# A change to a kernel

A Trainium2 kernel in raw Bass. Each change is traced through the code before it is run; then its result is given, and at the end why.

## The inputs

From the reference program:

~~~python
D_MODEL = 1024
BATCH = 1
SEQ = 256
DEPTH = 1
CHUNK = 64
Q_BLOCK = 128
TOKEN_BLOCK = 128
EPS = 1e-6
SB_HEADS = 8
SB_HEAD_DIM = 64
SB_WIDTH = SB_HEADS * SB_HEAD_DIM
MLA_HEADS = 8
MLA_NOPE_DIM = 64
MLA_ROPE_DIM = 32
MLA_QK_DIM = MLA_NOPE_DIM + MLA_ROPE_DIM
MLA_V_DIM = 64
MLA_Q_RANK = 384
MLA_KV_RANK = 256
MLA_WIDTH = MLA_HEADS * MLA_V_DIM
ROPE_THETA = 10000.0
MIX_WIDTH = SB_WIDTH + MLA_WIDTH
IN_SPLITS = (SB_WIDTH, 2 * SB_WIDTH, 3 * SB_WIDTH,
             3 * SB_WIDTH + MLA_Q_RANK,
             3 * SB_WIDTH + MLA_Q_RANK + MLA_KV_RANK)
IN_PROJ_WIDTH = 3 * SB_WIDTH + MLA_Q_RANK + MLA_KV_RANK + MLA_ROPE_DIM
PEER_HEADS = 8
PEER_N_KEYS = 128
PEER_N_EXPERTS = PEER_N_KEYS * PEER_N_KEYS
PEER_KEY_DIM = 256
PEER_HALF_DIM = PEER_KEY_DIM // 2
PEER_TOPK = 16
DEPTH_2 = 2
GRID_W = 64
CTX_LEN = 256
FOURIER_WIDTH = D_MODEL // 4
FOURIER_GROUPS = 4
FOURIER_GROUP_DIM = FOURIER_WIDTH // FOURIER_GROUPS
DIFF_WIDTH = D_MODEL - FOURIER_WIDTH
def setup_inputs(seed=0):
    out = dict(first_inputs(seed))
    for name, value in second_inputs(seed + 1).items():
        if name != "x":
            out[name + "_2"] = value
    return out
def setup_inputs(seed=0):
    import zlib
    import numpy as np
    out = dict(_drawn_inputs(seed))
    spreads = {}
    factors = {'cq_norm': 5.559,
     'ckv_norm': 3.715,
     'q_norm': 4.879,
     'k_norm': 4.94,
     'sb_out_norm': 4.996,
     'mla_out_norm': 5.003,
     'ffn_norm': 8.0,
     'peer_w_q': 4.932,
     'peer_sub_keys': 4.917,
     'peer_u': 5.431,
     'peer_v': 4.919,
     'mix_norm_g_2': 2.792,
     'ev_lambda_q2_2': 8.0,
     'ev_lambda_k2_2': 8.0,
     'ev_subln_g_2': 25.98,
     'od_pw1_b_2': 43.292,
     'od_dw_b_2': 34.499,
     'od_ln_g_2': 91.336,
     'od_ln_b_2': 200.0,
     'od_pw2_b_2': 156.907,
     'ada_b_2': 3.474,
     'ffn_norm_g_2': 8.0,
     'ev_lambda_q1_2': 6.025,
     'ev_lambda_k1_2': 3.77}
    for name, (base, spread) in spreads.items():
        noise = np.random.default_rng([zlib.crc32(name.encode()), seed]).standard_normal(out[name].shape)
        drawn = base * np.exp(spread * noise) if base else spread * noise
        out[name] = __import__('jax').numpy.asarray(drawn.astype(out[name].dtype))
    for name, factor in factors.items():
        out[name] = (out[name] * factor).astype(out[name].dtype)
    return out
~~~

## The kernel

This version passes the check below. Parts that the changes do not touch are left out, as marked.

~~~python
from contextlib import ExitStack
import numpy as np
import concourse.bass as bass
from concourse import mybir
ALU = mybir.AluOpType
ACT = mybir.ActivationFunctionType
F32 = mybir.dt.float32
F32R = mybir.dt.float32r
I32 = mybir.dt.int32
U32 = mybir.dt.uint32
AX = mybir.AxisListType
P = 128
T = 256
TB = T // P
D = 1024
KC = D // P
EPS = 1e-6
H1 = 8
SBD = 64
# ... lines 20 to 24 left out
H2, VD = 6, 128
S2 = 2 * T
# ... lines 27 to 30 left out
PE_CONV = (3, 4, 5, 6, 7)
# ... lines 32 to 37 left out
NB = 4
LAMBDA_INIT = 0.2
FF_PEEL, FF_UNROLL, FF_LOOPS = 3, 4, 4
GB = 4
# ... lines 42 to 47 left out
def plan_tiles():
# ... lines 49 to 57 left out
    t += [("eo", c) for c in range(8)]
    for layer in range(2):
        if layer:
            t += [("pw1", c) for c in range(16)] + [("pw2", c) for c in range(8)]
        for f in range(NF):
            t += [("a", layer, f), ("b", layer, f)]
            if f:
                t.append(("d", layer, f - 1))
        t.append(("d", layer, NF - 1))
    return t
def attention_rounds():
    for i in range(H1 + 4):
# ... lines 70 to 82 stand in the diff
        order += [("rep", c)] + ([("pw1", c + 3)] if c + 3 < KC else [])
        if c > PE_CONV[0]:
            order.append(("conv", c - 1))
    return order + [("rep", PE_CONV[-1]), ("conv", PE_CONV[-2]), ("mean", 0), ("conv", PE_CONV[-1])]
def plan_groups():
    uq, ukv = ([(what, tb, hf) for hf in range(2) for tb in range(TB)] for what in ("uq", "ukv"))
    g = [("lam",), ("norm", 0), ("in", 6), ("in", 7), ("in", 8), ("norm", 1), ("in", 0), ("norm", 2)]
    g += uq + [("in", 1)] + ukv + [("in", 2), ("in", 3), ("in", 4), ("in", 5)]
    for i, new, one, two_, three, four in attention_rounds():
        if three is not None:
            g.append(("pT", three))
        if new is not None:
            g.append(("z", new))
        if one is not None:
            g.append(("t", one))
        if new is not None:
            g.append(("qkT", new))
        if one is not None:
            g.append(("s", one))
        if i == H1 + 3:
            g.append(("norm", 3))
    g += [("norm", 4)] + [("wo", c) for c in range(4)]
    g += [("norm", 5)] + [("pq", c) for c in range(8)]
    g += [("ss", tb, q) for tb in range(TB) for q in range(4)]
    g += [("u", c) for c in range(UT // 2)]
    g += [("rt", 0), ("rt", 1)]
    g += [("u", c) for c in range(UT // 2, UT)]
    g += [("g", c) for c in range(T // GB)]
    g += [("vt", q) for q in range(4)]
    g += [("norm", 6), ("q", 2), ("f", 0), ("norm", 7)]
    g += [("fy", 0), ("fy", 1), ("fz", 0), ("fw", 0)]
# ... lines 114 to 125 stand in the diff
    g += [(what, c) for what, c in conv_order() if what != "rep" and (what, c) not in (("pw1", 0), ("pw1", 1))]
    g += [("norm", 10)] + [("pw2", c) for c in range(4)]
    g.append(("norm", 11))
    g += [(x, 1, f) for f in range(NF) for x in ("fa", "fb")]
    g.append(("norm", 12))
    return g
TILES = plan_tiles()
GROUPS = plan_groups()
TILE_NO = {name: n for n, name in enumerate(TILES)}
GROUP_NO = {name: n for n, name in enumerate(GROUPS)}
# ... lines 136 to 180 left out
def build(nc, d):
    with ExitStack() as ctx:
        def sb(name, shape, dt=F32):
            return ctx.enter_context(nc.sbuf_tensor(name, shape, dt))
        def sem(name):
            return ctx.enter_context(nc.semaphore(name))
# ... lines 187 to 209 left out
        small = sb("small", [P, 64])
# ... lines 211 to 214 left out
        acc = [ctx.enter_context(nc.psum_tensor(f"acc{i}", [P, 512], F32)) for i in range(4)]
# ... lines 216 to 219 left out
        ident, ones, iota = con("ident"), con("ones"), con("iota")
# ... lines 221 to 272 left out
        a3_spec = ([("cst2", c2n), ("ctx", 2048), ("hc", 2048), ("kall", H2 * S2), ("vall", 4 * H2 * VD),
                  ("qf", H2 * T), ("rot", H2 * T), ("fT", 2 * T), ("Y", TB * 512), ("ZT", 2 * T),
                  ("E0", 2 * S2), ("E1", 2 * S2), ("aT", 4 * T), ("oT", H2 * T), ("osq", H2 * T),
                  ("orn", H2 * T), ("mix2", 2048), ("fs", 2 * T), ("fg", 2 * T)])
        a3, a3_at = cut(a3_spec), offsets(a3_spec)[0]
        hch, hcl = (nc.alloc_sbuf_tensor_at(name, [P, KC, T], F32R, offset=arena_at + 4 * a3_at[place][0])
                    for name, place in (("hch", "ctx"), ("hcl", "osq")))
        c2 = {k: a3["cst2"][:, a:b] for k, (a, b) in c2o.items()}
        ctxT = a3["ctx"].rearrange("p (c t) -> p c t", t=T)
        hc = a3["hc"].rearrange("p (c t) -> p c t", t=T)
        kall = a3["kall"].rearrange("p (h s) -> p h s", h=H2)
        vall = a3["vall"].rearrange("p (s n) -> p s n", s=4)
        qf = a3["qf"].rearrange("p (h t) -> p h t", h=H2)
        rot = a3["rot"].rearrange("p (h t) -> p h t", h=H2)
# ... lines 287 to 294 stand in the diff
        fg = a3["fg"].rearrange("p (b t) -> p b t", b=2)
        a4 = cut([("up", KC * UPW), ("cv", 2048), ("cv2", 2048), ("xc", 2048), ("sig", 512),
                  ("diag", len(PE_CONV) * TAPG * P), ("rep", 2 * 4 * REPW)], base=c2n + 4096)
        upad = a4["up"].rearrange("p (c n) -> p c n", c=KC)
        cv = a4["cv"].rearrange("p (c t) -> p c t", t=T)
        cv2 = a4["cv2"].rearrange("p (c t) -> p c t", t=T)
# ... lines 301 to 347 left out
        rows_copied = sem("rows_copied")
        columns_made = sem("columns_made")
        ada_ready = sem("ada_ready")
        x_added = sem("x_added")
        v_by_act, v_by_dve = sem("v_by_act"), sem("v_by_dve")
        rotated = sem("rotated")
# ... lines 354 to 362 stand in the diff
        final = sem("final")
        o_done, o_moved = sem("o_done"), sem("o_moved")
        mo_done, mo_moved = sem("mo_done"), sem("mo_moved")
        latent_weights = sem("latent_weights")
        gates = sem("gates")
        padded = sem("padded")
# ... lines 369 to 397 left out
        def full(eng, name):
            b = GROUP_NO[name] % NB
            if name in LAST_TILE:
                used(eng, LAST_TILE[name])
            else:
                eng.wait_ge(bank_full[b], bank_fills(name))
            return psr[b]
        def drains(ins, name):
            return ins.then_inc(bank_drained[GROUP_NO[name] % NB], 1)
        def drained(eng, name):
            b, u = use(GROUP_NO[name], NB)
            eng.wait_ge(bank_drained[b], u + 1)
# ... lines 410 to 417 left out
            def do(self, ins):
                ins.then_inc(self.s, 1)
                self.n += 1
                self.eng.wait_ge(self.s, self.n)
# ... lines 422 to 488 left out
        def _(pe):
            mm = nc.tensor.matmul
            g_at = [0]
            def bank(name):
                assert GROUPS[g_at[0]] == name, (GROUPS[g_at[0]], name)
                b, u = use(g_at[0], NB)
                g_at[0] += 1
                if u:
                    pe.wait_ge(bank_drained[b], u)
                return psr[b]
            def fills(ins, name):
                ins.then_inc(bank_full[GROUP_NO[name] % NB], 1)
# ... lines 501 to 504 left out
            def norm(k, n, src=None):
                ps = bank(("norm", k))
                assert n == NORM_CHUNKS[k]
                for c in range(n):
                    if c % 2 == 0:
                        pe.wait_ge(squares, squares_before(k) + c // 2 + 1)
                    last = mm(ps[:, 0:T], ones, sq[:, c * T:(c + 1) * T], start=(c == 0), stop=(c == n - 1))
                fills(last, ("norm", k))
            def raw_product(n, out, width, start=True, sums=None, turn=0):
# ... lines 514 to 517 left out
                for k in range(KC):
                    if sums is not None and k % 2 == 0:
                        pe.wait_ge(squares, squares_before(sums) + k // 2 + 1)
                        for c in (k, k + 1):
                            last = mm(ps[:, 0:T], ones, sq[:, c * T:(c + 1) * T], start=(c == 0), stop=(c == KC - 1),
                                      skip_group_check=True)
# ... lines 524 to 531 left out
                for k in range(KC):
                    last = mm(out[:, 0:cols], wl[:, b, k * P:(k + 1) * P], raw_h[:, k, 0:cols], start=False, stop=True,
                              skip_group_check=True)
# ... lines 535 to 608 left out
            def columns(pair):
                pe.wait_ge(rows_copied, pair + 1)
                for m in range(2):
                    n = 4 * pair + 2 * m
                    last = mm(acc[0][:, n:n + 2], rows[:, pair % 2, m * P:(m + 1) * P], con("sel"), start=True, stop=True,
                              skip_group_check=True)
# ... lines 615 to 660 left out
            def log_sums(hd):
                ps = bank(("t", hd))
                pe.wait_ge(fails, hd + 1)
# ... lines 664 to 671 left out
            for i, new, one, two_, three, four in attention_rounds():
# ... lines 673 to 708 left out
                if four is not None:
# ... lines 710 to 712 left out
                    outputs(acc[3], lambda tb: vt[:, tb, four, :], two["PT"][:, four % 2, :], four).then_inc(mo_done, 1)
# ... lines 714 to 773 left out
            def expert_out(it=None, first=False):
                for j in range(KC):
# ... lines 776 to 779 left out
                    def products(act_part, weights, start=False, stop=False):
                        for tb in range(TB):
                            for half in range(2):
                                last = mm(acc[2 * tb + half][:, :], act_part[:, j, tb * P:(tb + 1) * P],
                                          weights[:, w, half * 512:(half + 1) * 512], start=start, stop=stop,
                                          skip_group_check=True)
# ... lines 786 to 837 left out
            banks = [(what, parts, bank((what, "B"))) for what, parts in (("v2", h_parts), ("vc", hc_parts))]
            split_tokens([TILE_NO["ev", m] for m in range(2)], 256,
                         [(ps[:, tb * T:(tb + 1) * T], what, parts, tb) for what, parts, ps in banks for tb in range(TB)])
            split_tokens([TILE_NO["ev", 2 + m] for m in range(4)], 512,
                         [(acc[2 * s + tb][:, :], (s, tb), parts, tb) for s, parts in enumerate((hc_parts, h_parts))
                          for tb in range(TB)])
            pe.wait_ge(rotated, 2)
            for what, i in diff_order():
                hd, tb = i // 2, i % 2
                if what == "s2":
                    for c in range(2):
                        ps = bank(("s2", i, c))
# ... lines 850 to 876 stand in the diff
                fills(features(ps, "eo", c, mix2), ("eo", c))
            def ffn(layer):
                per = 3 * FF_UNROLL
                def up(what, f, it, turn=None):
                    n = TILE_NO[what, layer, f]
                    b, ub = use(GROUP_NO["f" + what, layer, f], NB)
                    pe.wait_ge(bank_drained[b], at(it, 2 * FF_UNROLL, lambda g: g // NB, GROUP_NO["f" + what, layer, f]))
                    if f < 2 and it is None:
                        raw_product(n, psr[b], T + 2, sums=(8, 11)[layer] if (what, f) == ("a", 0) else None, turn=(2, 4)[layer])
# ... lines 886 to 915 left out
            def packed_conv(c):
# ... lines 917 to 919 left out
                for k in range(TAPG):
                    for b in range(4):
                        last = mm(ps[32 * b:32 * b + 32, 0:T], diag[:, n, k, 32 * b:32 * b + 32],
                                  rep[:, n % 2, b, 4 * k:4 * k + T], start=(k == 0), stop=(k == TAPG - 1),
                                  skip_group_check=True)
# ... lines 925 to 954 left out
        def _(act):
            st = Steps(act, act_step)
            A = nc.scalar.activation
            def norm(k, src, n, waits, prev=None, piece_ready=None, gain=None, shift=None, first=None, first_at=0, second_at=2):
                for s, v in waits:
                    if v is None:
                        drained(act, s)
                    else:
                        act.wait_ge(s, v)
                if shift is not None:
                    A(raw_h[:, :, T:T + 1], shift.unsqueeze(2), ACT.Copy).then_inc(shift_high, 1)
                if prev is not None:
                    full(act, prev)
                for q in range((n + 1) // 2):
                    if first is not None and q == first_at:
                        split_high(first)
                    if first is not None and q == second_at:
                        split_high(first + 1)
                    if piece_ready:
                        piece_ready(q)
                    c0, c1 = 2 * q, min(2 * q + 2, n)
                    A(sq[:, c0 * T:c1 * T], src[:, c0:c1, :], ACT.Square).then_inc(squares, 1)
                    if gain is not None:
                        for c in (c0, c0 + 1):
                            ins = A(raw_h[:, c, 0:T], src[:, c, :], ACT.Copy, scale=gain[:, c:c + 1])
                        ins.then_inc(raw_high, 1)
            def added(n, step=1):
                return lambda q: act.wait_ge(x_added, n + step * (q + 1))
            def rootof(k):
                drained(act, ("norm", k))
                A(rms[:, :], ms[:, :], ACT.Sqrt).then_inc(root, 1)
# ... lines 986 to 994 left out
            drains(A(small[:, 2:4], ps[:, 0:2], ACT.Exp), ("lam",))
# ... lines 996 to 1004 left out
            def mod(layer, part):
                a = 48 * layer + 8 * part
                return ada[:, a:a + 8, 0]
# ... lines 1008 to 1011 left out
            def latent_ready(what):
                for hf in range(2):
                    for tb in range(TB):
# ... lines 1015 to 1022 left out
                        drains(ins, (what, tb, hf))
            def head_roots(n):
                act.wait_ge(head_ms, n + 1)
                A(small[:, 24 + 16 * n:40 + 16 * n], small[:, 8:24], ACT.Sqrt).then_inc(head_root, 1)
# ... lines 1027 to 1035 left out
            for c in IN_ORDER:
# ... lines 1037 to 1056 left out
                drains(ins, ("in", c))
# ... lines 1058 to 1074 left out
            for i, new, one, two_, three, four in attention_rounds():
                if two_ is not None:
                    drained(act, ("t", two_))
                    A(two["dd"][:, two_ % 2, :], two["la"][:, two_ % 2, :], ACT.Exp).then_inc(weights_in, 1)
# ... lines 1079 to 1089 left out
                    drains(ins, ("s", two_))
                if three is not None:
# ... lines 1092 to 1094 left out
                    drains(A(two["PT"][:, three % 2, :], ps[:, 0:ATT], ACT.Copy), ("pT", three))
# ... lines 1096 to 1105 left out
                if new is not None:
                    ps = full(act, ("qkT", new))
                    drains(A(qkT[0:QKD, new, :], ps[0:QKD, :], ACT.Copy), ("qkT", new))
                if three is not None and three % 2:
                    act.wait_ge(o_done, three + 1)
                    A(sbT[:, three // 2, :], acc[1][:, 0:T], ACT.Copy).then_inc(o_moved, 1)
# ... lines 1112 to 1115 left out
                if four is not None and four % 2:
                    act.wait_ge(mo_done, four + 1)
                    A(mlaT[:, four // 2, :], acc[3][:, 0:T], ACT.Copy).then_inc(mo_moved, 1)
# ... lines 1119 to 1122 left out
            norm(5, x[:, :, :], KC, [], prev=("norm", 4), piece_ready=lambda q: drained(act, ("wo", q)),
# ... lines 1124 to 1130 left out
            for c in range(2, 8):
                highs_after(("pq", 2 * c), ("pq", 2 * c + 1))
                ps = full(act, ("pq", c))
                drains(A(qT[:, 2 * c:2 * c + 2, :], ps[:, :], ACT.Copy), ("pq", c))
            split_high(TILE_NO["u", 0])
            split_high(TILE_NO["u", 1])
            for tb in range(TB):
                for q in range(4):
                    ps = full(act, ("ss", tb, q))
                    drains(A(sc[:, tb, 4 * q:4 * q + 4, :], ps[:, :].rearrange("p (m n) -> p m n", n=NKEY), ACT.Copy),
                           ("ss", tb, q))
            g0, t0 = GROUP_NO["u", 0], TILE_NO["u", 0]
            def activate(it=None, last=0):
                for i in range(NB):
# ... lines 1145 to 1151 left out
                    part = arena[:, at_:at_ + 512] if it is None else arena[:, bass.ds(at_, 512)]
                    A(part, psr[b][:, :], ACT.Gelu).then_inc(bank_drained[b], 1)
            turns = UT // NB
            for tb, (lo, hi) in enumerate(((0, 3), (3, turns // 2))):
# ... lines 1156 to 1158 left out
                A(r_b[:, :, :], r_b[:, :, :], ACT.Exp).then_inc(router_exp, 1)
            for n in range(2):
                ps = full(act, ("rt", n))
                A(rT[:, 3, n * P:(n + 1) * P], ps[:, 2 * P:3 * P], ACT.Copy, scale=-1.0)
                drains(A(rT[:, 0:3, n * P:(n + 1) * P], ps[:, 0:3 * P].rearrange("p (q t) -> p q t", q=3), ACT.Copy),
# ... lines 1164 to 1167 left out
            def weigh(g_no):
# ... lines 1169 to 1172 left out
                A(row, iota, ACT.Abs, scale=-1.0, bias=rT[:, 0, t:t + 1]).then_inc(distances, 1)
                act.wait_ge(distances, g_no + 1)
                A(row, row, ACT.Relu, scale=rT[:, 3, t:t + 1], bias=rT[:, 2, t:t + 1]).then_inc(rows_by_act, 1)
# ... lines 1176 to 1184 left out
            def c_highs(j, it=None):
                a = j * T if it is None else it * (KC * T) + j * T
                part = arena[:, a:a + T] if it is None else arena[:, bass.ds(a, T)]
                A(hh[:, j % KC, :], part, ACT.Copy).then_inc(c_high, 1)
# ... lines 1189 to 1204 left out
            for half in range(2):
                A(vtok[:, half, :], acc[half][:, :], ACT.Copy).then_inc(v_by_act, 1)
            norm(6, x[:, :, :], KC, [], prev=("g", T // GB - 1), piece_ready=lambda q: drained(act, ("vt", q)),
# ... lines 1208 to 1214 left out
            for c in range(1, 3):
                if c == 2:
                    highs_after(("eq", 2 * c), ("eq", 2 * c + 1))
                    ps = full(act, ("q", c))
                    drains(A(qf[:, 2 * c:2 * c + 2, :], ps[:, :].rearrange("p (h t) -> p h t", h=2), ACT.Copy), ("q", c))
# ... lines 1220 to 1223 left out
            drains(A(fT[:, :, :], ps[:, :].rearrange("p (h t) -> p h t", h=2), ACT.Copy), ("f", 0))
            rootof(7)
            for tb in range(TB):
                ps = full(act, ("fy", tb))
                drains(A(Y[:, tb, :], ps[:, :], ACT.Copy), ("fy", tb))
# ... lines 1229 to 1231 left out
            drains(A(ZT[:, :, :], ps[:, :].rearrange("p (h t) -> p h t", h=2), ACT.Copy), ("fz", 0))
            ps = full(act, ("fw", 0))
            drains(A(mix2[:, 6:8, :], ps[:, :].rearrange("p (h t) -> p h t", h=2), ACT.Copy), ("fw", 0))
            for c in range(3):
                highs_after(("ek", 2 * c), ("ek", 2 * c + 1))
                ps = full(act, ("k", c))
                drains(A(kall[:, 2 * c:2 * c + 2, T:S2], ps[:, :].rearrange("p (h t) -> p h t", h=2), ACT.Copy), ("k", c))
                ps = full(act, ("kc", c))
                drains(A(kall[:, 2 * c:2 * c + 2, 0:T], ps[:, :].rearrange("p (h t) -> p h t", h=2), ACT.Copy), ("kc", c))
            highs_after(("ev", 0), ("ev", 1))
            for what, s in (("v2", 2), ("vc", 0)):
                ps = full(act, (what, "B"))
                drains(A(vall[:, s:s + 2, 512:768], ps[:, :].rearrange("p (b n) -> p b n", b=2), ACT.Copy), (what, "B"))
            highs_after(("ev", 2), ("ev", 3))
# ... lines 1246 to 1281 stand in the diff
                    n = TILE_NO[name] + 2
                    if n <= TILE_NO["d", layer, NF - 1]:
                        split_high(n, it, per)
                def step(f, it=None):
                    b = GROUP_NO["fa", layer, f] % NB
                    raw = f < 2 and it is None
                    if raw:
                        turn, shift = (3, 5)[layer], mod(layer, 3)
# ... lines 1290 to 1292 left out
                        A(fs[:, f, :], fs[:, f, :], ACT.Silu, bias=small[:, 8 + f:9 + f]).then_inc(silued_raw, 1)
# ... lines 1294 to 1297 left out
                        A(fgh[:, f, :], fg[:, f, :], ACT.Copy).then_inc(fg_high, 1)
# ... lines 1299 to 1307 left out
                    A(fs[:, f % 2, :], psr[b][:, 0:T], ACT.Silu).then_inc(bank_drained[b], 1)
                    ahead(("b", layer, f), it)
                    q = NF * layer + f + 1
                    act.wait_ge(gated, q if it is None else it * FF_UNROLL + q)
                    if f >= 2:
                        used(act, TILE_NO["d", layer, f - 2], it, per)
                    A(fgh[:, f % 2, :], fg[:, f % 2, :], ACT.Copy).then_inc(fg_high, 1)
# ... lines 1315 to 1321 stand in the diff
            norm(9, x[:, :, :], KC, [], prev=("norm", 8), piece_ready=added(0, 2),
                 gain=gsc[:, 3, :], shift=mod(1, 0), first=TILE_NO["pw1", 0])
            rootof(9)
            for q in range(3):
                highs_after(("pw1", q))
                h_highs(4, mod(1, 0), (q,))
            h_highs(4, mod(1, 0), (3,))
            highs_after(("pw1", 3))
            pb = par("pw1_b")
            def gate_of(c):
                if c >= 2:
                    highs_after(("pw1", 2 * c), ("pw1", 2 * c + 1))
                if c < 2:
                    act.wait_ge(rescaled, c + 1)
                    A(csig[:, c, :], csig[:, c, :], ACT.Sigmoid, bias=small[:, 10 + c:11 + c]).then_inc(gates, 1)
# ... lines 1337 to 1343 left out
            def replicas(c):
# ... lines 1345 to 1347 left out
                for b in range(4):
                    act.wait_ge(rep_made, 4 * n + b + 1)
                    A(rep[:, n % 2, b, :], acc[b][:, 0:REPW], ACT.Copy).then_inc(rep_moved, 1)
            for what, c in conv_order():
# ... lines 1352 to 1355 left out
                elif what == "conv":
                    ps = full(act, ("conv", c))
                    drains(A(cv[:, c, :], ps[:, 0:T], ACT.Identity, bias=par("dw_b")[:, c:c + 1]), ("conv", c))
            norm(10, xc[:, :, :], KC, [], prev=("norm", 9), piece_ready=lambda q: act.wait_ge(centred, q + 1))
# ... lines 1360 to 1373 left out
        def _(dve):
            V = nc.vector
            st = Steps(dve, dve_step)
            TT, TS, STT = V.tensor_tensor, V.tensor_scalar, V.scalar_tensor_tensor
            def norm(k, n=D):
                ps = full(dve, ("norm", k))
                drains(TS(ms[:, :], ps[:, 0:T], 1.0 / n, EPS, ALU.mult, ALU.add), ("norm", k))
                dve.wait_ge(root, k + 1)
                st.do(V.reciprocal(rinv[:, :], rms[:, :]))
# ... lines 1383 to 1387 left out
            def normalise(turn, gain, shift=None, between={}):
                def piece(q):
# ... lines 1390 to 1393 left out
                def low(q):
                    dve.wait_ge(h_high, 4 * turn + q + 1)
                    if shift is None:
                        part = slice(2 * q, 2 * q + 2)
# ... lines 1398 to 1418 left out
            def shift_low(turn, shift):
                dve.wait_ge(shift_high, turn)
                TT(raw_h[:, :, T + 1:T + 2], shift.unsqueeze(2), raw_h[:, :, T:T + 1], ALU.subtract)
# ... lines 1422 to 1435 left out
            def mod(layer, part, col=0):
                a = 48 * layer + 8 * part
                return ada[:, a:a + 8, col]
            dve.wait_ge(small_loaded, 48)
            lam = par("lambdas")
            TT(small[0:64, 0:2], lam[0:64, 0:4:2], lam[0:64, 1:4:2], ALU.mult).then_inc(lam_in, 1)
# ... lines 1442 to 1449 left out
            subln = small[:, 6:7]
# ... lines 1451 to 1473 left out
            for n, (src, gname) in enumerate(((qt, "q_norm"), (kt, "k_norm"))):
                what = ("uq", "ukv")[n]
                for tb in range(TB):
                    for hf in range(2):
                        drained(dve, (what, tb, hf))
# ... lines 1479 to 1486 left out
                TS(hm, hm, 1.0 / QKD, EPS, ALU.mult, ALU.add).then_inc(head_ms, 1)
# ... lines 1488 to 1492 left out
                sn, cs = (sc_[:, q, :, :].unsqueeze(2).broadcast_to([P, TB, H1, 16]) for q in range(2))
# ... lines 1494 to 1498 left out
                TT(x2, rm[:, 2, :, :, :], rm[:, 3, :, :, :], ALU.add).then_inc(qk_ready, 1)
            for i, new, one, two_, three, four in attention_rounds():
                if two_ is not None:
# ... lines 1502 to 1510 left out
                    TS(e[:, P:ATT], e[:, P:ATT], sm(b, 7), None, ALU.mult).then_inc(probs, 1)
# ... lines 1512 to 1515 left out
                if new is not None:
# ... lines 1517 to 1523 left out
                    drains(TT(two["dd"][:, b, :], ps[:, 0:ATT], sp_, ALU.subtract), ("z", new))
                if one is not None:
# ... lines 1526 to 1530 left out
                    TS(stat[:, b, 2:4], stat[:, b, 0:2], -QKD ** -0.5, None, ALU.mult).then_inc(neg_max, 1)
# ... lines 1532 to 1535 left out
            for c in range(4):
                ps = full(dve, ("wo", c))
                xs = x[:, 2 * c:2 * c + 2, :]
                drains(TT(xs, ps[:, :].rearrange("p (c t) -> p c t", c=2), xs, ALU.add), ("wo", c))
# ... lines 1540 to 1548 left out
            for c in range(2):
                ps = full(dve, ("pq", c))
                drains(TT(qT[:, 2 * c:2 * c + 2, :], ps[:, :].rearrange("p (c t) -> p c t", c=2),
# ... lines 1552 to 1569 left out
            for tb in range(TB):
# ... lines 1571 to 1594 left out
                TT(r_out[:, tb, 2, :].rearrange("p (h k) -> p h k", h=PH), r_b[:, :, :],
                   small[:, 48:56].unsqueeze(2).broadcast_to([P, PH, TOPK]), ALU.mult).then_inc(routed, 1)
            def modulations():
                dve.wait_ge(columns_made, NADA // 2)
                ada_b = par("ada_b")
                TT(ada[:, :, :], acc[0][:, 0:2 * NADA].rearrange("p (n c) -> p n c", c=2),
                   ada_b.unsqueeze(2).broadcast_to([P, NADA, 2]), ALU.add).then_inc(ada_ready, 1)
# ... lines 1602 to 1612 left out
            def rows_of(t, b):
                TS(oneA[:, b, 0, :], iota, rT[:, 0, bass.ds(t, 1)], rT[:, 2, bass.ds(t, 1)], ALU.is_equal, ALU.mult)
                TT(oneB[:, b, :, :], iota.unsqueeze(1).broadcast_to([P, GB, P]),
                   rT[:, 1, bass.ds(t, GB)].unsqueeze(2).broadcast_to([P, GB, P]), ALU.is_equal).then_inc(rows_by_dve, 1)
            def onto(it, i):
                b = (GROUP_NO["g", 0] + i) % NB
                dve.wait_ge(bank_full[b], it + bank_fills(("g", i)))
                part = act_out[:, :, bass.ds(it * (NB * GB) + i * GB, GB)]
# ... lines 1621 to 1636 left out
            def c_lows(j, it=None):
                a = j * T if it is None else it * (KC * T) + j * T
                part = arena[:, a:a + T] if it is None else arena[:, bass.ds(a, T)]
                dve.wait_ge(c_high, j + 1 if it is None else it * KC + (j + 1))
                TT(hl[:, j % KC, :], part, hh[:, j % KC, :], ALU.subtract).then_inc(c_low, 1)
# ... lines 1642 to 1656 left out
            for half in range(2):
                V.tensor_copy(vtok[:, 2 + half, :], acc[2 + half][:, :]).then_inc(v_by_dve, 1)
            shift_low(1, mod(0, 0))
            for q in range(4):
                ps = full(dve, ("vt", q))
                xs = x[:, 2 * q:2 * q + 2, :]
                drains(TT(xs, ps[:, :].rearrange("p (c t) -> p c t", c=2), xs, ALU.add), ("vt", q))
# ... lines 1664 to 1680 left out
            for n in range(2):
# ... lines 1682 to 1691 left out
                ins = TT(src, src, rot[:, :, :], ALU.add)
                ins.then_inc(rotated, 1)
                dve.wait_ge(rotated, n + 1)
            for i in range(2 * H2 + 1):
                if i < 2 * H2:
                    b = i % 2
                    for c in range(2):
                        ps = full(dve, ("s2", i, c))
                        ins = V.reduce_max(sm(b, c), ps[:, :], AX.X)
                    st.do(ins)
                    TS(stat[:, b, 2:4], stat[:, b, 0:2], -SBD ** -0.5, None, ALU.mult).then_inc(neg_max2, 1)
                if i >= 1:
                    n = i - 1
                    b = n % 2
                    drained(dve, ("s2", n, 0))
# ... lines 1707 to 1727 stand in the diff
                    f = 2 * c + m
                    ins = STT(out=x[:, f, :], in0=ps[:, m * T:(m + 1) * T], scalar=mod(0, 2)[:, f:f + 1],
                              in1=x[:, f, :], op0=ALU.mult, op1=ALU.add)
                drains(ins, ("eo", c))
                drained(dve, ("eo", c))
                if c:
# ... lines 1734 to 1737 left out
            def ffn(layer):
                per = 3 * FF_UNROLL
                def rescale_a(f):
# ... lines 1741 to 1743 left out
                    drains(TT(fs[:, f, :], psr[b][:, 0:T], rinv[:, :], ALU.mult), ("fa", layer, f))
                def step(f, it=None):
# ... lines 1746 to 1750 left out
                    if f < 2 and it is None:
                        def rescale_b():
                            used(dve, TILE_NO["b", layer, f])
                            raw_shift(small[:, 10 + f:11 + f], psr[bb])
                            drains(TT(fg[:, f, :], psr[bb][:, 0:T], rinv[:, :], ALU.mult), ("fb", layer, f))
                        def gate():
                            drained(dve, ("fb", layer, f))
                            dve.wait_ge(silued_raw, 2 * layer + f + 1)
                            STT(out=fg[:, f, :], in0=fg[:, f, :], scalar=small[:, 10 + f:11 + f], in1=fs[:, f, :],
                                op0=ALU.add, op1=ALU.mult).then_inc(gated, 1)
                        def gated_low():
                            dve.wait_ge(fg_high, q)
                            TT(fgl[:, f, :], fg[:, f, :], fgh[:, f, :], ALU.subtract).then_inc(fg_low, 1)
# ... lines 1764 to 1778 left out
                    TT(fg[:, f % 2, :], psr[bb][:, 0:T], fs[:, f % 2, :], ALU.mult).then_inc(bank_drained[bb], 1)
# ... lines 1780 to 1782 left out
                    TT(fgl[:, f % 2, :], fg[:, f % 2, :], fgh[:, f % 2, :], ALU.subtract).then_inc(fg_low, 1)
# ... lines 1784 to 1806 left out
            def gate(c):
                if c < 2:
# ... lines 1809 to 1812 left out
                    TT(csig[:, c, :], acc[2 * c + 1][:, 0:T], rinv[:, :], ALU.mult).then_inc(rescaled, 1)
# ... lines 1814 to 1821 left out
                drains(STT(out=upad[:, c, PADL:PADL + T], in0=ps[:, 0:T], scalar=pb[:, 2 * c:2 * c + 1],
                           in1=csig[:, c % 2, :], op0=ALU.add, op1=ALU.mult), ("pw1", c))
            chunks = range(PE_CONV[0])
            def convolve(k0, k1):
                n = len(chunks)
                with dve.Fori(k0, k1) as k:
                    for i, c in enumerate(chunks):
                        dve.wait_ge(dve_step, k * n + (st.n + i - k0 * n - n + 1))
                        STT(out=cv[:, c, :], in0=upad[:, c, bass.ds(k, T)], scalar=dw[:, bass.ds(k + c * CONV, 1)],
                            in1=cv[:, c, :], op0=ALU.mult, op1=ALU.add).then_inc(dve_step, 1)
# ... lines 1832 to 1834 left out
            for c in chunks:
# ... lines 1836 to 1839 left out
                TS(cv[:, c, :], upad[:, c, 0:T], dw[:, c * CONV:c * CONV + 1], par("dw_b")[:, c:c + 1],
                   ALU.mult, ALU.add).then_inc(dve_step, 1)
# ... lines 1842 to 1850 left out
            drains(TS(ms[:, :], ps[:, 0:T], 1.0 / D, None, ALU.mult), ("mean", 0))
# ... lines 1852 to 1871 left out
            for c in range(4):
# ... lines 1873 to 1877 left out
                drains(ins, ("pw2", c))
                drained(dve, ("pw2", c))
                xs = x[:, 2 * c:2 * c + 2, :]
                TT(xs, xs, cv2[:, 2 * c:2 * c + 2, :], ALU.add).then_inc(x_added, 1)
# ... lines 1882 to 1893 left out
        def _(pool):
# ... lines 1895 to 1924 left out
            pieces = [(i, k) for i in range(len(PE_CONV)) for k in range(2)]
# ... lines 1926 to 2045 left out
~~~

## The check

Each version is built for the chip and then run in the instruction-level simulator with its race detector on. The run must end, and the outputs must be finite and agree with the reference within bounds. A version can fail by a data race, a semaphore race, a deadlock, NaN or inf, wrong values, a read of memory that it has not written, or a refusal by the build. The simulator fills memory that was never written with NaN and refuses most reads of bytes that still belong to an earlier tile.

## Change 1, to the kernel above

~~~diff
--- before.py
+++ after.py
@@ -70,13 +70,15 @@
         yield i, (i if i < H1 else None), (i - 1 if 1 <= i <= H1 else None), (i - 2 if 2 <= i < H1 + 2 else None),\
             (i - 3 if 3 <= i < H1 + 3 else None), (i - 4 if i >= 4 else None)
 def diff_order():
-    for i in range(2 * H2 + 3):
+    for i in range(2 * H2 + 5):
         if i < 2 * H2:
             yield "s2", i
         if 2 <= i < 2 * H2 + 2:
             yield "aT", i - 2
-        if i >= 3 and i % 2 == 0:
+        if i % 2 == 0 and 4 <= i < 2 * H2 + 3:
             yield "o2", (i - 4) // 2
+        if i % 2 == 0 and i >= 6:
+            yield "sums", (i - 6) // 2
 def conv_order():
     order = [("pw1", c) for c in range(PE_CONV[0] + 3)]
     for c in PE_CONV[:-1]:
@@ -114,12 +116,8 @@
     for c in range(3):
         g += [("k", c), ("kc", c)]
     g += [("v2", "B"), ("vc", "B")]
-    for what, i in diff_order():
-        if what == "s2":
-            g += [("s2", i, 0), ("s2", i, 1)]
-        else:
-            g.append((what, i))
-    g += [("sn", p) for p in range(3)] + [("eo", c) for c in range(4)]
+    g += [("s2", i, c) for i in range(2 * H2) for c in range(2)]
+    g += [("rt2", p) for p in range(3)] + [("eo", c) for c in range(4)]
     g.append(("norm", 8))
     g += [(x, 0, f) for f in range(NF) for x in ("fa", "fb")]
     g.append(("norm", 9))
@@ -287,8 +285,11 @@
         fT = a3["fT"].rearrange("p (c t) -> p c t", c=2)
         Y = a3["Y"].rearrange("p (b n) -> p b n", b=TB)
         ZT = a3["ZT"].rearrange("p (c t) -> p c t", c=2)
-        E01 = [a3[k].rearrange("p (b s) -> p b s", b=2) for k in ("E0", "E1")]
-        aT = a3["aT"].rearrange("p (s t) -> p s t", s=4)
+        E01 = [[a3[k][:, b * S2:(b + 1) * S2] for b in range(2)] + [a3[last]]
+               for k, last in (("E0", "fs"), ("E1", "fg"))]
+        aT = [a3["aT"].rearrange("p (s t) -> p s t", s=4), a3["rot"][:, 0:4 * T].rearrange("p (s t) -> p s t", s=4)]
+        osq = a3["osq"].rearrange("p (h t) -> p h t", h=H2)
+        roots = a3["orn"].rearrange("p (n t) -> p n t", t=P)
         oT = a3["oT"].rearrange("p (h t) -> p h t", h=H2)
         mix2 = a3["mix2"].rearrange("p (c t) -> p c t", t=T)
         fs = a3["fs"].rearrange("p (b t) -> p b t", b=2)
@@ -354,9 +355,9 @@
         values_in = sem("values_in")
         neg_max2 = sem("neg_max2")
         diff_probs = sem("diff_probs")
-        o_squares = sem("o_squares")
-        o_root = sem("o_root")
-        mixed2 = sem("mixed2")
+        aT_made, aT_moved = sem("aT_made"), sem("aT_moved")
+        o2_made, o2_moved = sem("o2_made"), sem("o2_moved")
+        o_summed, o_means, o_root, o_spread = sem("o_summed"), sem("o_means"), sem("o_root"), sem("o_spread")
         conv_sum = sem("conv_sum")
         centred = sem("centred")
         silued = sem("silued")
@@ -850,27 +851,35 @@
                         fills(mm(ps[:, :], qf[64 * c:64 * c + 64, hd, tb * P:(tb + 1) * P],
                                  kall[64 * c:64 * c + 64, hd, :], start=True, stop=True), ("s2", i, c))
                 elif what == "aT":
-                    ps = bank(("aT", i))
+                    if i == 0:
+                        pe.wait_ge(values_in, 4)
+                    if i >= 2:
+                        pe.wait_ge(aT_moved, i - 1)
                     pe.wait_ge(diff_probs, i + 1)
                     for s in range(4):
-                        last = nc.tensor.transpose(ps[:, s * P:(s + 1) * P], E01[0][:, i % 2, s * P:(s + 1) * P],
-                                                   ident)
-                    fills(last, ("aT", i))
+                        last = nc.tensor.transpose(acc[i % 2][:, s * P:(s + 1) * P], E01[0][i % 3][:, s * P:(s + 1) * P], ident)
+                    last.then_inc(aT_made, 1)
+                elif what == "o2":
+                    if i:
+                        pe.wait_ge(o2_moved, i)
+                    pe.wait_ge(aT_moved, 2 * i + 2)
+                    for s in range(4):
+                        last = mm(acc[2][:, 0:T], vall[:, s, i * VD:(i + 1) * VD], aT[i % 2][:, s, :],
+                                  start=(s == 0), stop=(s == 3), skip_group_check=True)
+                    last.then_inc(o2_made, 1)
                 else:
-                    ps = bank(("o2", i))
-                    drained(pe, ("aT", 2 * i))
-                    drained(pe, ("aT", 2 * i + 1))
-                    if i == 0:
-                        pe.wait_ge(values_in, 4)
-                    for s in range(4):
-                        last = mm(ps[:, 0:T], vall[:, s, i * VD:(i + 1) * VD], aT[:, s, :],
-                                  start=(s == 0), stop=(s == 3))
-                    fills(last, ("o2", i))
+                    pe.wait_ge(o2_moved, i + 1)
+                    for tb in range(TB):
+                        n = 2 * (2 * i + tb)
+                        last = mm(acc[3][:, n:n + 2], osq[:, i, tb * P:(tb + 1) * P], ones[:, 0:2], start=True, stop=True,
+                                  skip_group_check=True)
+                    last.then_inc(o_summed, 1)
             for p_ in range(3):
-                ps = bank(("sn", p_))
-                pe.wait_ge(o_squares, p_ + 1)
-                fills(mm(ps[:, :], ones, a3["osq"][:, p_ * 512:(p_ + 1) * 512], start=True, stop=True), ("sn", p_))
-            pe.wait_ge(mixed2, 3)
+                ps = bank(("rt2", p_))
+                pe.wait_ge(o_spread, p_ + 1)
+                fills(mm(ps[:, :], ones, a3["orn"][:, p_ * 512:(p_ + 1) * 512], start=True, stop=True), ("rt2", p_))
+            for p_ in range(3):
+                drained(pe, ("rt2", p_))
             drained(pe, ("fw", 0))
             for c in range(4):
                 ps = bank(("eo", c))
@@ -1246,36 +1255,31 @@
             used(act, TILE_NO["ev", 5])
             for s in range(4):
                 A(vall[:, s, 0:512], acc[s][:, :], ACT.Copy).then_inc(values_in, 1)
-            for i in range(2 * H2 + 3):
-                if i < 2 * H2:
+            for what, i in diff_order():
+                if what == "s2":
                     b = i % 2
                     act.wait_ge(neg_max2, i + 1)
                     for c in range(2):
                         ps = full(act, ("s2", i, c))
-                        if i >= 2 and c == 0:
-                            full(act, ("aT", i - 2))
-                            act.wait_ge(diff_probs, i - 1)
-                        drains(A(E01[c][:, b, :], ps[:, :], ACT.Exp, scale=SBD ** -0.5,
+                        if i >= 3 and c == 0:
+                            act.wait_ge(aT_made, i - 2)
+                            act.wait_ge(diff_probs, i - 2)
+                        drains(A(E01[c][i % 3], ps[:, :], ACT.Exp, scale=SBD ** -0.5,
                                  bias=sm(b, 2 + c), accum_out=sm(b, 4 + c)), ("s2", i, c))
-                if 2 <= i < 2 * H2 + 2:
-                    n = i - 2
-                    ps = full(act, ("aT", n))
-                    if n >= 2:
-                        full(act, ("o2", n // 2 - 1))
-                    drains(A(aT[:, :, (n % 2) * P:(n % 2 + 1) * P], ps[:, :].rearrange("p (s t) -> p s t", s=4),
-                             ACT.Copy), ("aT", n))
-                if i >= 3 and i % 2 == 0:
-                    hd = (i - 4) // 2
-                    ps = full(act, ("o2", hd))
-                    drains(A(oT[:, hd, :], ps[:, 0:T], ACT.Copy), ("o2", hd))
-            drained(act, ("o2", H2 - 1))
-            drained(act, ("o2", H2 - 2))
-            pieces = [slice(p_ * 512, (p_ + 1) * 512) for p_ in range(3)]
-            for piece in pieces:
-                A(a3["osq"][:, piece], a3["oT"][:, piece], ACT.Square).then_inc(o_squares, 1)
-            for p_, piece in enumerate(pieces):
-                drained(act, ("sn", p_))
-                A(a3["orn"][:, piece], a3["osq"][:, piece], ACT.Sqrt).then_inc(o_root, 1)
+                    if i == 2 * H2 - 1:
+                        nc.scalar.preload_act_table_set("sqrt_and_others")
+                elif what == "aT":
+                    act.wait_ge(aT_made, i + 1)
+                    if i >= 4:
+                        act.wait_ge(o2_made, i // 2 - 1)
+                    A(aT[i // 2 % 2][:, :, (i % 2) * P:(i % 2 + 1) * P],
+                      acc[i % 2][:, :].rearrange("p (s t) -> p s t", s=4), ACT.Copy).then_inc(aT_moved, 1)
+                elif what == "o2":
+                    act.wait_ge(o2_made, i + 1)
+                    A(osq[:, i, :], acc[2][:, 0:T], ACT.Square)
+                    A(oT[:, i, :], acc[2][:, 0:T], ACT.Copy).then_inc(o2_moved, 1)
+            act.wait_ge(o_means, 1)
+            A(small[:, 20:32], small[:, 8:20], ACT.Sqrt).then_inc(o_root, 1)
             def ffn(layer):
                 per = 3 * FF_UNROLL
                 def ahead(name, it):
@@ -1315,7 +1319,7 @@
                     if f:
                         ahead(("d", layer, f - 1), it)
                 over_ff(act, step)
-            norm(8, x[:, :, :], KC, [(mixed2, 3)], prev=("norm", 7), piece_ready=lambda q: drained(act, ("eo", q)),
+            norm(8, x[:, :, :], KC, [(("rt2", 2), None)], prev=("norm", 7), piece_ready=lambda q: drained(act, ("eo", q)),
                  gain=gsc[:, 2, :], shift=mod(0, 3), first=TILE_NO["a", 0, 0], first_at=3, second_at=3)
             rootof(8)
             ffn(0)
@@ -1707,21 +1711,23 @@
                     drained(dve, ("s2", n, 1))
                     st.do(V.reciprocal(stat[:, b, 6:8], stat[:, b, 4:6]))
                     st.do(TT(sm(b, 7), sm(b, 7), lam_s, ALU.mult))
-                    e0, e1 = E01[0][:, b, :], E01[1][:, b, :]
+                    e0, e1 = E01[0][n % 3], E01[1][n % 3]
                     st.do(TS(e1, e1, sm(b, 7), None, ALU.mult))
                     STT(out=e0, in0=e0, scalar=sm(b, 6), in1=e1, op0=ALU.mult, op1=ALU.subtract)\
                         .then_inc(diff_probs, 1)
+            dve.wait_ge(o_summed, H2)
+            TS(small[:, 8:20], acc[3][:, 0:4 * H2:2], 1.0 / VD, EPS, ALU.mult, ALU.add).then_inc(o_means, 1)
+            dve.wait_ge(o_root, 1)
+            st.do(V.reciprocal(small[:, 20:32], small[:, 20:32]))
             for p_ in range(3):
-                ps = full(dve, ("sn", p_))
-                drains(TS(a3["osq"][:, p_ * 512:(p_ + 1) * 512], ps[:, :], 1.0 / VD, EPS, ALU.mult, ALU.add),
-                       ("sn", p_))
+                part = slice(4 * p_, 4 * p_ + 4)
+                TT(roots[:, part, :], ident.unsqueeze(1).broadcast_to([P, 4, P]),
+                   small[:, 20 + 4 * p_:24 + 4 * p_].unsqueeze(2).broadcast_to([P, 4, P]), ALU.mult).then_inc(o_spread, 1)
             for p_ in range(3):
                 piece = slice(p_ * 512, (p_ + 1) * 512)
-                dve.wait_ge(o_root, p_ + 1)
-                st.do(V.reciprocal(a3["orn"][:, piece], a3["orn"][:, piece]))
-                STT(out=a3["mix2"][:, piece], in0=a3["oT"][:, piece], scalar=subln, in1=a3["orn"][:, piece],
-                    op0=ALU.mult, op1=ALU.mult).then_inc(mixed2, 1)
-            shift_low(2, mod(0, 3))
+                ps = full(dve, ("rt2", p_))
+                drains(STT(out=a3["mix2"][:, piece], in0=a3["oT"][:, piece], scalar=subln, in1=ps[:, :],
+                           op0=ALU.mult, op1=ALU.mult), ("rt2", p_))
             for c in range(4):
                 ps = full(dve, ("eo", c))
                 for m in range(2):
~~~

### Trace

1. Hunks in order.
 - `diff_order`: 17 trips instead of 15, with `o2` bounded and a new `sums` item.
 - `plan_groups`: aT/o2/sn groups go; 24 s2 groups, then 3 `rt2`.
 - Views: `E01` becomes three slots (third is `fs`/`fg`), `aT` two slots (second in `rot`), plus `osq` and `roots`.
 - Semaphores: nine new ones replace `o_squares`, the old `o_root` and `mixed2`.
 - PE: aT in acc[0]/acc[1], o2 in acc[2], sums in acc[3], rt2 in ring banks.
 - ACT: new loop, table preload, Square beside Copy, one small Sqrt.
 - ACT norm 8: waits on rt2 instead of `mixed2`.
 - DVE: statistics in `small[:, 8:32]`, diagonal blocks in `orn`, and `shift_low(2, mod(0, 3))` removed.

2. Run `diff_order` with H2 = 6. Trip 2 gives s2 2, aT 0. Trip 4 gives s2 4, aT 2, o2 0. Trip 6 gives s2 6, aT 4, o2 1, sums 0. Trip 13 gives aT 11. Trip 14 gives o2 5, sums 4. Trip 16 gives sums 5. All 12, 12, 6 and 6 items appear once. PE still calls `bank` as s2 0..11, rt2, eo, matching GROUPS. The total drops from 45 to 27 groups, a shift of 18, so later banks rotate by two; the printed users take their bank from `GROUP_NO`.

3. Does three-slot E let ACT overwrite live data? At s2 3, `act.wait_ge(aT_made, i - 2)` is 1 and `diff_probs` is 1: weights 0 are transposed and E1 slot 0 is consumed. At s2 11 both are 9, covering weights 8 in slot 2. Slot 2 is `fs`/`fg`, 2*T = 512 floats, equal to S2. The shapes agree.

4. `stat` keeps two slots while the wait weakened from n = i-2 to n = i-3. Can ACT's `accum_out=sm(b, 4 + c)` at i hit a pending read by DVE at n = i-2? ACT first waits `neg_max2` i+1. DVE issues that increment in trip i, after trip i-1 ran the `st.do(V.reciprocal(...))` for n = i-2, which waits for completion. At i = 2, neg_max2 = 3 follows the reciprocal for 0. That wait supplies the missing order.

5. PSUM for aT. aT 0 waits `values_in` 4, so all four acc banks are copied out. aT 2 reuses acc[0] after `aT_moved` 1; aT 11 reuses acc[1] after 10. ACT reads the other bank meanwhile. o2 i waits `o2_moved` i before rewriting acc[2], and its first use is covered by the same values_in wait. Sums write acc[3] only, and nobody reads that bank until `o_summed` 6, so no bank collision arises.

6. aT in SBUF. Head 2 (i = 4) rewrites slot 0 after `o2_made` 1; i = 10 rewrites slot 1 after 4, which covers head 3. o2 1 needs `aT_moved` 4. The `rot` slot uses 1024 of 1536 floats; DVE waits `rotated` 2 before its first neg_max2, and ACT waits for neg_max2 before that slot. No rotation access remains there.

7. Cycle hunt. PE s2 3 needs the banks of s2 1, drained by ACT after neg_max2 2. aT 0 needs diff_probs 1, which DVE does in trip 1 after s2 1 fills. ACT's aT 4 needs o2_made 1; PE issues o2 0 before aT 4, needing aT_moved 2, already given. At the tail, sums 5 needs o2_moved 6, ACT's last loop item. No printed ring of waits closes.

8. `osq` shares bytes with `hcl`, and `orn` its tail. ACT writes `osq` only after `o2_made`, after PE's context products; DVE writes `orn` after `o_summed` 6. Square precedes the incremented Copy on ACT's strict FIFO, and PE's sums wait `o2_moved` i+1. Both products are ordered before their readers.

9. Arithmetic of the norm. n = 2*(2*i+tb) ends at 22, so 24 columns; `0:4 * H2:2` picks 12, fitting `small[:, 8:20]`. Square sums over 128 value rows give token-per-partition means. After Sqrt and the waited reciprocal, block n of `roots` is ident times root n; `ones` times it broadcasts that root over partitions. Piece p_ holds blocks 4p_..4p_+3, matching `oT` heads 2p_ and 2p_+1. The final STT has one PSUM input, which the Trainium skill's PSUM page allows for VectorE. The two-column matmul has a like in `columns`.

10. ffn reuse of `small` 8 to 11, `fs` and `fg`: DVE's next writes follow o_root and o_summed, so ACT's Sqrt and the transposes are over. eo waits all three rt2 drains, replacing `mixed2` 3; ACT's norm 8 waits the last one.

11. The removed `shift_low(2, mod(0, 3))`. It wrote `raw_h[:, :, T + 1:T + 2]`, the low part of the shift left by rounding to column T. No added line restores it, and norm 8 still writes column T. `up("a", 0, 0)` calls `raw_product(n, psr[b], T + 2, ...)`, so PE reads column T+1. Is it unwritten? `shift_low(1, mod(0, 0))` filled it earlier, so it holds a stale but finite low part, unless unseen code rewrites `raw_h`. No increment hangs on its printed TT, so no count goes short.

12. How large is that error? It is one rounding residue replaced by another, of the order of the high format's last bit of the shift, only in chunks f < 2 of layer 0's a and b products. All other chunks use normalised activations. The residue is tiny beside the shift, and it is diluted over the feed-forward sum. The bounds and the format's exact width are not printed.

13. Weighing: synchronisation and shapes close. The riskiest new access is the accumulator slot of step 4, closed by the `neg_max2` wait. The one real defect is the stale low column: certain on every schedule, finite, and probably below the check's bounds, with wrong values as the alternative. The forecast is a narrow pass.

Verdict before the run: it passes the check (chance of passing: 55 in 100).

### Result

The version read memory that it had not written, or went out of bounds.

~~~text
RuntimeError: Attempt to read data for sbuf tensor raw_h_51 (id: 29) accessed memory that's potentially conflicting with
  - arena (line 182, 
~~~

## Trying a fix

Step 11 names the fault: `shift_low(2, mod(0, 3))` is gone. The message's read of `raw_h_51` (id 29) is likely the T+2-column product reading column T+1, whose bytes likely passed to `arena` (line 182; cut there) after `shift_low(1, ...)`. The call must return before `eo`.

~~~diff
--- before.py
+++ after.py
@@ -1729,4 +1729,5 @@
                 drains(STT(out=a3["mix2"][:, piece], in0=a3["oT"][:, piece], scalar=subln, in1=ps[:, :],
                            op0=ALU.mult, op1=ALU.mult), ("rt2", p_))
+            shift_low(2, mod(0, 3))
             for c in range(4):
                 ps = full(dve, ("eo", c))
~~~

Column T+1 is again written from layer 0's shift before the first raw product. The call waits for `shift_high` 2, which norm 8 gives after `rt2` 2 drains, and DVE has already issued that drain, so no cycle forms. The write again precedes the `eo` drains, as before the change. A hidden second fault in the new norm or its semaphores is the remaining risk; the recount finds none. Chance of passing: 87 in 100.

The patched version passed the check.

The pass confirms that the missing `shift_low(2, mod(0, 3))` was the fault; the patched version was not run on a chip. The restored call cures it and keeps all the rest of the change. That `arena` bytes overwrote the column remains inferred, since lines left out decide it. "The call must return before `eo`" is too strict: any point would serve that is ordered after norm 8's write of column T and before the first raw product, once no other tensor's use of the bytes lies in between.

## Why change 1 failed

Every column that `raw_product` reads needs a write that no other tensor's use of the bytes has undone. By the message `raw_h` shares bytes with `arena`; its allocation is among the lines left out. Before the change, the call between the mixer's normalisation and the `eo` drains wrote the low half of layer 0's shift. Without it a chip would multiply whatever the shared bytes hold, a harm that follows from the code's data flow and was not run.

The trace in hindsight. Step 11 found the place and then closed it wrongly. It asked "Is it unwritten?" and answered that the column "holds a stale but finite low part", on the assumption that `raw_h` keeps its bytes up to layer 0's a and b products. Its proviso "unless unseen code rewrites `raw_h`" looked only for a writer of that name.

The printed code gave reason to doubt this. `hch` and `hcl` are placed by `nc.alloc_sbuf_tensor_at` with `offset=arena_at + ...`, so tensors are laid over the arena under other names. Views of the arena such as `E0` and `orn` are written after `shift_low(1, mod(0, 0))`. The check states that most reads of bytes that still belong to an earlier tile are refused, so a lost write had to be judged by the owner of the bytes.

Step 12 then weighed a rounding residue, which presumed that the old column survives, and step 13 made the outcome a narrow pass. Step 1 also miscounts: the diff adds eight semaphores, the new `o_root` included, and not nine; nothing in the failure rests on that.

To carry over. When a change deletes a write to part of a buffer whose full width is still read, name the writer of those bytes for this use; in a kernel that lays tensors over a shared arena, an earlier write under the same name counts only if no other tensor has taken those bytes since.
